# A change to a kernel

A Trainium2 kernel in Tile. Each change is traced through the code before it is run; then its result is given, and at the end why.

## The inputs

From the reference program:

~~~python
D_MODEL = 1024
BATCH = 1
SEQ = 256
DEPTH = 1
HEAD_DIM = 64
CONV_WIDTH = D_MODEL // 4
RET_WIDTH = D_MODEL // 4
ATT_WIDTH = D_MODEL // 2
MIX_WIDTH = CONV_WIDTH + RET_WIDTH + ATT_WIDTH
RET_HEADS = RET_WIDTH // HEAD_DIM
ATT_HEADS = ATT_WIDTH // HEAD_DIM
CONV_K = 31
RET_CHUNK = 128
MOBA_BLOCK = 256
MOBA_TOPK = 3
Q_CHUNK = 32
RMS_EPS = 1e-6
LN_EPS = 1e-5
NEG = -1e30
IN_SIZES = (CONV_WIDTH, CONV_WIDTH, CONV_WIDTH,
            RET_WIDTH, RET_WIDTH, RET_WIDTH, RET_WIDTH,
            ATT_WIDTH, ATT_WIDTH, ATT_WIDTH, ATT_WIDTH)
IN_WIDTH = sum(IN_SIZES)
SPLIT_POINTS = tuple(int(s) for s in np.cumsum(IN_SIZES)[:-1])
kernel_name = "hymba_conv_retention_moba_hybrid"
_drawn_inputs = setup_inputs
def setup_inputs(seed: int = 0) -> dict:
    key = jax.random.key(seed)
    ks = jax.random.split(key, 12)
    f32 = jnp.float32
    x = jax.random.normal(ks[0], (BATCH, SEQ, D_MODEL), f32)
    norm_g = 1.0 + 0.05 * jax.random.normal(ks[1], (DEPTH, D_MODEL), f32)
    w_in = jax.random.normal(ks[2], (DEPTH, D_MODEL, IN_WIDTH), f32) * D_MODEL ** -0.5
    conv_w = jax.random.normal(ks[3], (DEPTH, CONV_K, CONV_WIDTH), f32) * CONV_K ** -0.5
    conv_b = 0.02 * jax.random.normal(ks[4], (DEPTH, CONV_WIDTH), f32)
    conv_ln_g = 1.0 + 0.05 * jax.random.normal(ks[5], (DEPTH, CONV_WIDTH), f32)
    conv_ln_b = 0.02 * jax.random.normal(ks[6], (DEPTH, CONV_WIDTH), f32)
    conv_pw_w = jax.random.normal(ks[7], (DEPTH, CONV_WIDTH, CONV_WIDTH), f32) * CONV_WIDTH ** -0.5
    conv_pw_b = 0.02 * jax.random.normal(ks[8], (DEPTH, CONV_WIDTH), f32)
    w_out = jax.random.normal(ks[9], (DEPTH, MIX_WIDTH, D_MODEL), f32) * MIX_WIDTH ** -0.5
    final_g = 1.0 + 0.05 * jax.random.normal(ks[10], (D_MODEL,), f32)
    return {"x": x, "norm_g": norm_g, "w_in": w_in, "conv_w": conv_w, "conv_b": conv_b,
            "conv_ln_g": conv_ln_g, "conv_ln_b": conv_ln_b, "conv_pw_w": conv_pw_w,
            "conv_pw_b": conv_pw_b, "w_out": w_out, "final_g": final_g}
def setup_inputs(seed=0):
    import zlib
    import numpy as np
    out = dict(_drawn_inputs(seed))
    spreads = {}
    factors = {'conv_b': 8.0, 'conv_ln_g': 5.448, 'conv_ln_b': 8.0, 'conv_pw_b': 8.0}
    for name, (base, spread) in spreads.items():
        noise = np.random.default_rng([zlib.crc32(name.encode()), seed]).standard_normal(out[name].shape)
        drawn = base * np.exp(spread * noise) if base else spread * noise
        out[name] = __import__('jax').numpy.asarray(drawn.astype(out[name].dtype))
    for name, factor in factors.items():
        out[name] = (out[name] * factor).astype(out[name].dtype)
    return out
~~~

## The kernel

This version passes the check below.

~~~python
from contextlib import ExitStack
import numpy as np
import concourse.bass as bass
import concourse.tile as tile
from concourse import mybir
from concourse.masks import make_identity
from concourse._compat import with_exitstack
F32 = mybir.dt.float32
BF16 = mybir.dt.bfloat16
F32R = mybir.dt.float32r
AF = mybir.ActivationFunctionType
ALU = mybir.AluOpType
PSUM = bass.MemoryType.PSUM
P = 128
SEQ = 256
D = 1024
KC = D // P
HD = 64
TAPS = 31
RET_HEADS = 4
ATT_HEADS = 8
GW = 512
WARM = 8
RAW, PARTS = 7, 8
SPLIT_AHEAD, LOAD_AHEAD = 4, 6
ON_DVE = set(range(11))
A_VAL, A_GLU, A_GATE, R_Q, R_K, R_V, R_GATE, M_Q, M_K, M_V, M_GATE = (
    0, 256, 512, 768, 1024, 1280, 1536, 1792, 2304, 2816, 3328)
FIRST = [(A_VAL, P), (A_GLU, P), (A_VAL + P, P), (A_GLU + P, P), (R_V, 256), (R_GATE, 256)]
STEPS = ["rq0", "rk0", "rq1", "rk1", "ag0", "ag1"] + [f"mv{i}" for i in range(4)] + \
    [f"mg{i}" for i in range(4)] + ["mq0", "pw"] + [f"{a}{i}" for i in range(4) for a in ("mq", "mk")][1:]
SLOT = {"rq": R_Q, "rk": R_K, "ag": A_GATE, "mg": M_GATE, "mq": M_Q, "mk": M_K}
ROW = {"mv": M_V}
CH = 32
FILL = {"rq0": 4, "rk0": 5, "rq1": 4, "rk1": 4, "ag0": 4, "ag1": 5, "mv0": 5, "mv1": 5, "mv2": 5, "mv3": 5, "mg0": 5,
        "mg1": 5, "mg2": 6}
@with_exitstack
def hybrid(ctx: ExitStack, tc: tile.TileContext, xt, xn, wi, wo, taps, pw, fg, dec, bias, out):
    nc = tc.nc
    const = ctx.enter_context(tc.tile_pool(name="const", bufs=1))
    rawp = ctx.enter_context(tc.tile_pool(name="rawp", bufs=RAW))
    hlp = ctx.enter_context(tc.tile_pool(name="hlp", bufs=PARTS))
    work = ctx.enter_context(tc.tile_pool(name="work", bufs=2))
    psum = ctx.enter_context(tc.tile_pool(name="psum", bufs=6, space=PSUM))
    accp = ctx.enter_context(tc.tile_pool(name="accp", bufs=2, space=PSUM))
    ctx.enter_context(tc.manual_schedule())
    def bank(name):
        return psum.tile([P, 512], F32, name=name, tag="ps")
    def side(name):
        return accp.tile([P, 512], F32, name=name, tag="acc")
    w_of = lambda n: nc.const_aps.tensor(1.0, [P, n], BF16)
    p_warm = side("p_warm")
    for _ in range(WARM):
        nc.tensor.matmul(p_warm, w_of(P), w_of(512), start=True, stop=True)
    tiny = const.tile([P, 2], F32, name="tiny")
    nc.gpsimd.memset(tiny, 0.0)
    nc.scalar.activation(tiny[:, 1:2], tiny[:, 0:1], AF.Sigmoid)
    mhalf = const.tile([P, 8], F32, name="mhalf")
    nc.gpsimd.memset(mhalf, -0.5)
    ident = const.tile([P, P], F32, name="ident")
    make_identity(nc, ident)
    u = const.tile([P, 2, TAPS - 1 + SEQ], F32, name="u")
    nc.gpsimd.memset(u[:, :, :TAPS - 1], 0.0)
    units = []
    for k in range(KC):
        for i in range(2 if k < 2 else 1):
            n = GW if k < 2 else 2 * GW
            units.append((wi, k * 2 * GW + i * GW, n, f"g{k}_{i}"))
    ROWS = len(units)
    at_step, off = {}, KC * 2 * GW
    for name in STEPS:
        at_step[name] = len(units)
        if name == "pw":
            units.append((pw, 0, 512, name))
        else:
            units.append((wi, off, 2 * GW, name))
            off += 2 * GW
    WO = len(units)
    units += [(wo, h * KC * GW + 2 * i * GW, 2 * GW, f"o{h}_{i}") for i in range(4) for h in range(2)]
    raws, parts = {}, {}
    def load(j):
        src, off, n, name = units[j]
        raws[j] = rawp.tile([P, 1024], F32, name="raw_" + name, tag="raw")[:, :n]
        nc.sync.dma_start(out=raws[j], in_=src[:, off:off + n])
    def high(j):
        n, name = units[j][2:]
        hi = hlp.tile([P, 1024], F32R, name="hi_" + name, tag="hi")[:, :n]
        lo = hlp.tile([P, 1024], F32R, name="lo_" + name, tag="lo")[:, :n]
        nc.scalar.copy(out=hi, in_=raws[j])
        parts[j] = hi, lo
    def low(j):
        hi, lo = parts[j]
        eng = nc.vector if j in ON_DVE else nc.gpsimd
        eng.tensor_tensor(out=lo, in0=raws.pop(j), in1=hi.bitcast(F32), op=ALU.subtract)
    at = {"load": 0, "split": 0}
    def ahead(j):
        while at["load"] < min(len(units), j + LOAD_AHEAD + 1) or at["split"] < min(len(units), j + SPLIT_AHEAD + 1):
            if at["split"] < min(at["load"], j + SPLIT_AHEAD + 1) and at["load"] - at["split"] >= RAW - 1 or \
                    at["load"] >= min(len(units), j + LOAD_AHEAD + 1):
                high(at["split"])
                low(at["split"])
                at["split"] += 1
            else:
                load(at["load"])
                extra.get(at["load"], lambda: None)()
                at["load"] += 1
    xt_sb = const.tile([P, CH + KC * SEQ], F32, name="xt_sb", tag="xt_dec")
    xh = const.tile([P, KC, SEQ], F32R, name="xh")
    xl = const.tile([P, KC, SEQ], F32R, name="xl")
    xn_sb = const.tile([P, 2, D], F32, name="xn_sb")
    ch = const.tile([P, CH], F32, name="ch")
    cb = [ch[:, 8 + c:9 + c] for c in range(2)]
    lng = [ch[:, 10 + c:11 + c] for c in range(2)]
    lnb = [ch[:, 12 + c:13 + c] for c in range(2)]
    pwb = [ch[:, 14 + c:15 + c] for c in range(2)]
    tp = const.tile([P, 2, TAPS], F32, name="tp")
    dec_sb = const.tile([P, RET_HEADS, 384], F32, name="dec_sb", tag="xt_dec")
    bias_sb = {0: const.tile([P, 4, 384], F32, name="bias0")}
    fg_sb = const.tile([P, D], F32, name="fg_sb")
    def load_x(k):
        a, b = (0 if k == 0 else CH + k * SEQ), CH + (k + 1) * SEQ
        nc.sync.dma_start(out=xt_sb[:, a:b], in_=xt[:, a:b])
    def load_fg():
        nc.sync.dma_start(out=fg_sb, in_=bass.AP(tensor=fg.tensor, offset=fg.offset, ap=[[0, P], [1, D]]))
    def load_bias(i):
        if i:
            bias_sb[i] = const.tile([P, 4, 384], F32, name="bias1", tag="xt_dec")
        nc.sync.dma_start(out=bias_sb[i], in_=bias[:, 4 * i:4 * i + 4])
    extra = {ROWS + 1: lambda: nc.sync.dma_start(out=tp, in_=taps),
             ROWS + 3: lambda: nc.sync.dma_start(out=dec_sb, in_=dec),
             ROWS + 9: lambda: load_bias(0),
             ROWS + 13: lambda: load_bias(1),
             WO + 7: load_fg}
    def x_chunk(k):
        src, g = xt_sb[:, CH + k * SEQ:CH + (k + 1) * SEQ], xt_sb[:, k:k + 1]
        if k == 0:
            nc.vector.tensor_scalar(xh[:, k], src, g, None, op0=ALU.mult)
        else:
            nc.scalar.activation(xh[:, k], src, AF.Copy, scale=g)
        nc.vector.scalar_tensor_tensor(xl[:, k], src, g, xh[:, k].bitcast(F32), op0=ALU.mult, op1=ALU.subtract)
    def rsqrt(dst, src, n, mul, add):
        t = work.tile([P, 8], F32, name="rs_t", tag="rs_t")[:, :n]
        nc.vector.tensor_scalar(t, src, mul, add, op0=ALU.mult, op1=ALU.add)
        nc.gpsimd.tensor_tensor(out=dst, in0=t, in1=mhalf[:, :n], op=ALU.pow)
    ss = const.tile([P, 2], F32, name="ss")
    rstd = const.tile([P, 2], F32, name="rstd")
    rb_sb = const.tile([P, SEQ], F32, name="rb_sb")
    def square(b):
        junk = work.tile([P, D], BF16, name="junk", tag="junk", bufs=1)
        nc.scalar.activation(junk, xn_sb[:, b], AF.Square, accum_out=ss[:, b:b + 1])
    def mm3(p, lh, ll, rh, rl, first, last):
        nc.tensor.matmul(p, lh, rh, start=first, stop=False)
        nc.tensor.matmul(p, ll, rh, start=False, stop=False)
        return nc.tensor.matmul(p, lh, rl, start=False, stop=last)
    pa = [bank(f"p_a{i}")[:, :SEQ] for i in range(4)]
    pv = [bank("p_rv0"), side("p_rv1")]
    def first_block(k, pieces):
        for w, part in ((0, 0), (0, 1), (1, 0)):
            for i, hi, lo in pieces:
                wt, xs = lo if w else hi, xl if part else xh
                flags = dict(start=(k == 0 and w == 0 and part == 0), stop=(k == KC - 1 and w == 1))
                if i == 0:
                    for c in range(4):
                        nc.tensor.matmul(pa[c], wt[:, c * P:(c + 1) * P], xs[:, k], **flags)
                else:
                    for b in range(2):
                        nc.tensor.matmul(pv[b], xs[:, k, b * P:(b + 1) * P], wt, **flags)
    j = 0
    load_x(0)
    for k in range(KC):
        mine = [j, j + 1] if k < 2 else [j]
        for m in mine:
            load(m)
        if k < KC - 1:
            load_x(k + 1)
        if k in (3, 5):
            nc.sync.dma_start(out=xn_sb[:, k // 4], in_=xn[:, k // 4])
        high(mine[0])
        x_chunk(k)
        low(mine[0])
        for m in mine[1:]:
            high(m)
            low(m)
        if k in (5, 6):
            square(k - 5)
        if k == 6:
            rsqrt(rstd, ss, 2, 1.0 / D, 1e-6)
        if k < 2:
            for i, m in enumerate(mine):
                first_block(k, [(i, *parts.pop(m))])
        else:
            hi, lo = parts.pop(j)
            first_block(k, [(i, hi[:, i * GW:(i + 1) * GW], lo[:, i * GW:(i + 1) * GW]) for i in range(2)])
        j += len(mine)
    nc.vector.tensor_copy(out=ch, in_=xt_sb[:, :CH])
    at["load"] = at["split"] = ROWS
    ahead(ROWS - 1)
    rb = side("p_rb")
    for b in range(2):
        nc.tensor.matmul(rb[:, b * P:(b + 1) * P], rstd[:, b:b + 1].to_broadcast([P, P]), ident, start=True, stop=True)
    nc.scalar.copy(out=rb_sb, in_=rb[:, :SEQ])
    mv = const.tile([P, 2, 512], F32, name="mv")
    mgate = const.tile([P, 4, SEQ], F32, name="mgate")
    rv = const.tile([P, 2, 256], F32, name="rv")
    rgate = const.tile([P, 2, 256], F32, name="rgate")
    def slot(name, between):
        hi, lo = parts.pop(at_step[name])
        p = bank("p_" + name)[:, :SEQ]
        for k in range(KC):
            s = slice(k * P, (k + 1) * P)
            nc.tensor.matmul(p, hi[:, s], xh[:, k], start=(k == 0), stop=False)
            nc.tensor.matmul(p, hi[:, s], xl[:, k], start=False, stop=False)
        for f in between:
            f()
        for k in range(KC):
            s = slice(k * P, (k + 1) * P)
            nc.tensor.matmul(p, lo[:, s], xh[:, k], start=False, stop=(k == KC - 1))
        return p
    row_banks = {}
    def row(name, between):
        hi, lo = parts.pop(at_step[name])
        g, i = name[:2], int(name[2])
        if i == 0:
            row_banks[g] = [bank(f"p_{g}{b}") for b in range(2)]
        for w in range(2):
            if w:
                for f in between:
                    f()
            for k in (2 * i, 2 * i + 1):
                s = slice((k % 2) * GW, (k % 2 + 1) * GW)
                for part in range(2 - w):
                    for b in range(2):
                        nc.tensor.matmul(row_banks[g][b], (xl if part else xh)[:, k, b * P:(b + 1) * P],
                                         (lo if w else hi)[:, s], start=(k == 0 and w == 0 and part == 0),
                                         stop=(k == KC - 1 and w == 1))
        return row_banks[g]
    def scaled(dst, p):
        nc.vector.tensor_tensor(out=dst, in0=p, in1=rb_sb, op=ALU.mult)
    yh = const.tile([P, KC, SEQ], F32R, name="yh")
    yl = const.tile([P, KC, SEQ], F32R, name="yl")
    def put_y(c, src):
        nc.scalar.copy(out=yh[:, c], in_=src)
        nc.vector.tensor_tensor(out=yl[:, c], in0=src, in1=yh[:, c].bitcast(F32), op=ALU.subtract)
    agate = const.tile([P, 2, SEQ], F32, name="agate")
    sh = const.tile([P, 2, SEQ], F32R, name="sh")
    sll = const.tile([P, 2, SEQ], F32R, name="sll")
    acc = [const.tile([P, SEQ], F32, name=f"acc{c}") for c in range(2)]
    sums = [side(f"sums{c}")[:, :SEQ] for c in range(2)]
    todo = [(c, t) for t in range(TAPS) for c in range(2)]
    def glu(c, val, gl):
        sg = work.tile([P, SEQ], F32, name="sg", tag="sg", bufs=1)
        scaled(sg, gl)
        nc.scalar.activation(sg, sg, AF.Sigmoid)
        scaled(val, val)
        nc.vector.tensor_tensor(out=u[:, c, TAPS - 1:], in0=val, in1=sg, op=ALU.mult)
    def fill(n):
        for c, t in todo[:n]:
            w = tp[:, c, t:t + 1]
            if t == 0:
                nc.vector.tensor_scalar(sums[c], u[:, c, :SEQ], w, cb[c], op0=ALU.mult, op1=ALU.add)
            else:
                to = acc if t == TAPS - 1 else sums
                nc.vector.scalar_tensor_tensor(to[c], u[:, c, t:t + SEQ], w, sums[c],
                                               op0=ALU.mult, op1=ALU.add)
        del todo[:n]
    yn = const.tile([P, 2, 256], F32, name="yn")
    def conv_norm():
        for b in range(2):
            p = bank(f"p_ln{b}")
            for c in range(2):
                nc.tensor.transpose(p[:, c * P:(c + 1) * P], acc[c][:, b * P:(b + 1) * P], ident)
            s6 = work.tile([P, 6], F32, name="ln_s", tag="ln_s")
            mvv = work.tile([P, 2], F32, name="ln_mv", tag="ln_mv")
            rs = work.tile([P, 1], F32, name="ln_r", tag="ln_r")
            nc.vector.bn_stats(out=s6, in_=p[:, :256])
            nc.vector.bn_aggr(out=mvv, in_=s6)
            rsqrt(rs, mvv[:, 1:2], 1, 1.0, 1e-5)
            norms.append((b, p, mvv, rs))
    norms = []
    def conv_scale():
        for b, p, mvv, rs in norms:
            nc.vector.tensor_scalar(yn[:, b], p[:, :256], mvv[:, 0:1], rs, op0=ALU.subtract, op1=ALU.mult)
    def conv_back():
        for c in range(2):
            p = bank(f"p_z{c}")[:, :SEQ]
            for b in range(2):
                nc.tensor.transpose(p[:, b * P:(b + 1) * P], yn[:, b, c * P:(c + 1) * P], ident)
            nc.scalar.activation(sh[:, c], p, AF.Silu, bias=lnb[c], scale=lng[c])
            nc.scalar.activation(p, p, AF.Silu, bias=lnb[c], scale=lng[c])
            nc.vector.tensor_tensor(out=sll[:, c], in0=p, in1=sh[:, c].bitcast(F32), op=ALU.subtract)
    def conv_point():
        pwh, pwl = parts.pop(at_step["pw"])
        for c in range(2):
            p = bank(f"p_pw{c}")[:, :SEQ]
            for k in range(2):
                s = slice(k * 256 + c * P, k * 256 + (c + 1) * P)
                mm3(p, pwh[:, s], pwl[:, s], sh[:, k], sll[:, k], k == 0, k == 1)
            nc.vector.scalar_tensor_tensor(p, p, pwb[c], agate[:, c], op0=ALU.add, op1=ALU.mult)
            put_y(c, p)
    rq, rk, st = {}, {}, {}
    def heads(p, name):
        t = work.tile([P, SEQ], F32, name=name, tag=name)
        scaled(t, p)
        return t
    def ret_scores(c):
        ps = [bank(f"p_st{2 * c + a}") for a in range(2)]
        for lhs, rhs, o, n in ((slice(0, P), slice(0, SEQ), 0, 256), (slice(P, SEQ), slice(P, SEQ), 256, P)):
            for a in range(2):
                r = slice(HD * a, HD * (a + 1))
                nc.tensor.matmul(ps[a][:, o:o + n], rk[c][r, lhs], rq[c][r, rhs], start=True, stop=True)
        for a in range(2):
            h = 2 * c + a
            st[h] = work.tile([P, 384], F32, name=f"st{h}", tag="st", bufs=4)
            nc.vector.tensor_tensor(out=st[h], in0=ps[a][:, :384], in1=dec_sb[:, h], op=ALU.mult)
    yr = const.tile([P, 2, 256], F32, name="yr")
    rets = []
    def ret_values():
        for b in range(2):
            p = bank(f"p_ro{b}")
            for h in range(RET_HEADS):
                hs = slice(h * HD, (h + 1) * HD)
                nc.tensor.matmul(p[:, hs], st[h][:, b * P:(b + 1) * P], rv[:, 0, hs], start=True, stop=(b == 0))
                if b:
                    nc.tensor.matmul(p[:, hs], st[h][:, SEQ:], rv[:, 1, hs], start=False, stop=True)
            mv_ = work.tile([P, RET_HEADS, 2], F32, name="gn_mv", tag="gn_mv")
            s6 = {}
            for h in range(RET_HEADS):
                hs = slice(h * HD, (h + 1) * HD)
                s6[h] = work.tile([P, 6], F32, name="gn_s", tag="gn_s", bufs=4)
                nc.vector.bn_stats(out=s6[h], in_=p[:, hs])
            for h in range(RET_HEADS):
                nc.vector.bn_aggr(out=mv_[:, h], in_=s6[h])
            rs = work.tile([P, RET_HEADS], F32, name="gn_r", tag="gn_r")
            rsqrt(rs, mv_[:, :, 1], RET_HEADS, 1.0, 1e-5)
            g3 = rgate[:, b].rearrange("p (h d) -> p h d", d=HD)
            nc.gpsimd.tensor_tensor(out=g3, in0=g3, in1=rs[:, :, None].to_broadcast([P, RET_HEADS, HD]), op=ALU.mult)
            p3 = p[:, :256].rearrange("p (h d) -> p h d", d=HD)
            nc.vector.tensor_tensor(out=p3, in0=p3, in1=mv_[:, :, 0:1].to_broadcast([P, RET_HEADS, HD]),
                                    op=ALU.subtract)
            rets.append(p)
    def ret_back():
        for b, p in enumerate(rets):
            nc.vector.tensor_tensor(out=yr[:, b], in0=p[:, :256], in1=rgate[:, b], op=ALU.mult)
        for c in range(2):
            p = bank(f"p_yr{c}")[:, :SEQ]
            for b in range(2):
                nc.tensor.transpose(p[:, b * P:(b + 1) * P], yr[:, b, c * P:(c + 1) * P], ident)
            put_y(2 + c, p)
    mq, mk, pt, pr = {}, {}, {}, {}
    def scores(hp):
        ps = [bank(f"p_sc{hp}{a}") for a in range(2)]
        for lhs, n, o in ((slice(P, 256), 256, 0), (slice(0, P), P, 256)):
            for a in range(2):
                r = slice(HD * a, HD * (a + 1))
                nc.tensor.matmul(ps[a][:, o:o + n], mq[hp][r, lhs], mk[hp][r, :n], start=True, stop=True)
        soft = []
        for a in range(2):
            h = 2 * hp + a
            pr[h] = work.tile([P, 384], F32, name="pr", tag="st", bufs=4)
            mn = work.tile([P, 2], F32, name="mn", tag="mn", bufs=4)
            sm = work.tile([P, 2], F32, name="sm", tag="sm", bufs=4)
            halves = ((1, slice(0, 256)), (0, slice(256, 384)))
            for b, s in halves:
                nc.vector.tensor_tensor_reduce(ps[a][:, s], ps[a][:, s], bias_sb[h // 4][:, h % 4, s], -0.125, 3.0e38,
                                               ALU.add, ALU.min, mn[:, b:b + 1])
                nc.scalar.activation(ps[a][:, s], ps[a][:, s], AF.Exp, bias=mn[:, b:b + 1], scale=-1.0,
                                     accum_out=sm[:, b:b + 1])
            soft.append((pr[h], ps[a], sm, halves))
        for p, e, sm, halves in soft:
            ri = work.tile([P, 2], F32, name="ri", tag="ri", bufs=4)
            nc.vector.reciprocal(ri, sm)
            for b, s in halves:
                nc.vector.tensor_scalar(p[:, s], e[:, s], ri[:, b:b + 1], None, op0=ALU.mult)
    def turn(hp):
        for a in range(2):
            h = 2 * hp + a
            p = bank(f"p_pt{h}")
            for o, s in ((0, 256), (P, 0), (256, P)):
                nc.tensor.transpose(p[:, o:o + P], pr[h][:, s:s + P], ident)
            pt[h] = work.tile([P, 384], F32, name="pt", tag="pt", bufs=3)
            (nc.scalar.copy if a else nc.vector.tensor_copy)(out=pt[h], in_=p[:, :384])
    def values(hp):
        p = bank(f"p_o{hp}")[:, :SEQ]
        for part in range(2):
            for a in range(2):
                h = 2 * hp + a
                hs, r = slice(h * HD, (h + 1) * HD), slice(HD * a, HD * (a + 1))
                if part == 0:
                    nc.tensor.matmul(p[r], mv[:, 0, hs], pt[h][:, :256], start=True, stop=False)
                else:
                    nc.tensor.matmul(p[r, P:], mv[:, 1, hs], pt[h][:, 256:], start=False, stop=True)
        nc.vector.tensor_tensor(out=p, in0=p, in1=mgate[:, hp], op=ALU.mult)
        put_y(4 + hp, p)
    first, mid, then = {}, {}, {}
    def plan(table, name, f, *args):
        table.setdefault(name, []).append(lambda: f(*args))
    def after(name, n):
        order = [s for s in STEPS if s != "pw"] + [f"o{k}" for k in range(4)]
        return order[order.index(name) + n]
    for c in range(2):
        plan(mid, after(f"rk{c}", 1), ret_scores, c)
    plan(mid, "mv0", ret_values)
    plan(then, "mv2", ret_back)
    plan(then, "mg3", conv_norm)
    plan(then, "mq0", conv_scale)
    plan(mid, "mk0", conv_back)
    plan(mid, "mk0", lambda: nc.scalar.activation(tiny[:, 1:2], tiny[:, 0:1], AF.Exp))
    plan(mid, "mk1", conv_point)
    for hp in range(4):
        k = f"mk{hp}"
        plan(mid, after(k, 1), scores, hp)
        plan(mid, after(k, 3), turn, hp)
        plan(mid, after(k, 4), values, hp)
    glu(0, pa[0], pa[1])
    glu(1, pa[2], pa[3])
    for b in range(2):
        nc.scalar.activation(rgate[:, b], pv[b][:, 256:], AF.Silu, scale=rstd[:, b:b + 1])
        nc.scalar.activation(rv[:, b], pv[b][:, :256], AF.Copy, scale=rstd[:, b:b + 1])
    for name in STEPS:
        g, i = name[:2], name[-1]
        ahead(at_step[name])
        for f in first.get(name, ()):
            f()
        between = mid.get(name, ())
        if g == "pw":
            for f in between:
                f()
        elif g in ROW:
            ps = row(name, between)
            if i == "3":
                for b in range(2):
                    nc.scalar.activation(mv[:, b], ps[b], AF.Copy, scale=rstd[:, b:b + 1])
        else:
            p = slot(name, between)
            if g in ("ag", "mg"):
                t = (agate if g == "ag" else mgate)[:, int(i)]
                scaled(t, p)
                nc.scalar.activation(t, t, AF.Silu)
            else:
                {"rq": rq, "rk": rk, "mq": mq, "mk": mk}[g][int(i)] = heads(p, g)
        for f in then.get(name, ()):
            f()
        fill(FILL.get(name, 0))
    ss2 = const.tile([P, 2, 3], F32, name="ss2")
    ps = {}
    def out_part(half, b, c0, k):
        p = ps[half, b, c0]
        n = p.shape[1]
        hi, lo = parts[WO + 2 * (k // 2) + half]
        c0 += (k % 2) * GW
        s = slice(b * P, (b + 1) * P)
        mm3(p, yh[:, k, s], yl[:, k, s], hi[:, c0:c0 + n], lo[:, c0:c0 + n], k == 0, k == KC - 1)
    keys = [(half, b, c0, n) for b in range(2) for half in range(2)
            for c0, n in (((0, 256), (256, 256)) if half and b else ((0, 512),))]
    for half, b, c0, n in keys:
        ps[half, b, c0] = (side if half and b else bank)(f"p_out{half}{b}{c0}")[:, :n]
    for k in range(4):
        ahead(WO + 2 * k)
        for half, b, c0, _ in keys[:2]:
            out_part(half, b, c0, k)
        for f in mid.get(f"o{k}", ()):
            f()
        for half, b, c0, _ in keys[2:]:
            out_part(half, b, c0, k)
        for f in then.get(f"o{k}", ()):
            f()
    for b in range(2):
        rs = slice(b * P, (b + 1) * P)
        pieces = [key for key in ps if key[1] == b]
        t = work.tile([P, 2], F32, name="fin_t", tag="fin_t")
        r = work.tile([P, 1], F32, name="fin_r", tag="fin_r")
        yg = work.tile([P, 768], F32, name="yg", tag="yg", bufs=1)
        early = 768 if b else GW
        if b == 0:
            for k in range(4, 7):
                for half, _, c0 in pieces:
                    out_part(half, b, c0, k)
        for i, (half, _, c0) in enumerate(pieces):
            for k in range(4 if b else 7, 8):
                out_part(half, b, c0, k)
            p = ps[half, b, c0]
            n = p.shape[1]
            cs = slice(half * GW + c0, half * GW + c0 + n)
            y = xn_sb[:, b, cs]
            now, old = t[:, i % 2:i % 2 + 1], t[:, 1 - i % 2:2 - i % 2]
            nc.vector.tensor_tensor(out=y, in0=p, in1=y, op=ALU.add)
            if cs.stop <= early:
                nc.gpsimd.tensor_tensor(out=yg[:, cs], in0=y, in1=fg_sb[:, cs], op=ALU.mult)
            if i != 2:
                junk = work.tile([P, D], BF16, name="junk", tag="junk", bufs=1)
                nc.scalar.activation(junk[:, :n], y, AF.Square, accum_out=ss2[:, b, i:i + 1])
            if i == 0:
                nc.vector.tensor_scalar(now, ss2[:, b, 0:1], 1.0 / D, 1e-6, op0=ALU.mult, op1=ALU.add)
            elif i == 1:
                nc.vector.scalar_tensor_tensor(now, ss2[:, b, i:i + 1], 1.0 / D, old, op0=ALU.mult, op1=ALU.add)
            else:
                sq = work.tile([P, 256], F32, name="sq", tag="sq", bufs=1)
                nc.vector.tensor_tensor_reduce(sq, y, y, 1.0 / D, old, ALU.mult, ALU.add, now)
        nc.gpsimd.tensor_tensor(out=r, in0=now, in1=mhalf[:, :1], op=ALU.pow)
        o = xn_sb[:, b]
        nc.vector.scalar_tensor_tensor(o[:, early:], o[:, early:], r, fg_sb[:, early:], op0=ALU.mult, op1=ALU.mult)
        nc.sync.dma_start(out=out[rs, early:], in_=o[:, early:])
        cs = slice(0, 256 if b else GW)
        nc.scalar.activation(o[:, cs], yg[:, cs], AF.Copy, scale=r)
        nc.scalar.dma_start(out=out[rs, cs], in_=o[:, cs])
        if b:
            nc.vector.tensor_scalar(o[:, 256:early], yg[:, 256:early], r, None, op0=ALU.mult)
            nc.sync.dma_start(out=out[rs, 256:early], in_=o[:, 256:early])
def _constants():
    h = np.arange(RET_HEADS, dtype=np.float64)
    log_g = np.log1p(-np.exp2(-5.0 - h))
    j = np.arange(P)[:, None]
    i = np.arange(SEQ)[None, :]
    diff = np.concatenate([i - j, (i - j)[:, :P]], axis=1).astype(np.float64)
    dec = np.where(diff >= 0, np.exp(log_g[:, None, None] * np.maximum(diff, 0.0)), 0.0) * HD ** -0.5
    p = np.arange(P)[:, None]
    d = np.concatenate([P + p - np.arange(SEQ)[None, :], p - np.arange(P)[None, :]], axis=1).astype(np.float64)
    slopes = 8.0 * 2.0 ** (-8.0 * (np.arange(ATT_HEADS) + 1.0) / ATT_HEADS)
    bias = -slopes[:, None] * np.where(d >= 0, d, 1e35)[:, None, :]
    return (np.ascontiguousarray(dec.transpose(1, 0, 2).astype(np.float32)), bias.astype(np.float32))
def kernel(x, norm_g, w_in, conv_w, conv_b, conv_ln_g, conv_ln_b, conv_pw_w, conv_pw_b, w_out, final_g):
    import concourse.bacc as _bacc
    from concourse.bass_utils import run_bass_kernel_spmd as _run
    f = lambda a: np.ascontiguousarray(np.asarray(a))
    x2 = f(x)[0]
    w3 = f(w_in)[0].reshape(KC, P, -1).transpose(1, 0, 2)
    groups = [FIRST]
    for name in STEPS:
        if name[:2] in SLOT:
            groups.append([(SLOT[name[:2]] + int(name[2]) * P, P)])
        elif name[-1] == "0" and name[:2] in ROW:
            groups.append([(ROW[name[:2]], GW)])
    wi = np.concatenate(
        [np.concatenate([w3[:, :, a:a + n] for a, n in g], axis=2).reshape(P, -1) for g in groups], axis=1)
    wo3 = f(w_out)[0].reshape(KC, P, D).transpose(1, 0, 2)
    wo = np.concatenate([wo3[:, :, h * GW:(h + 1) * GW].reshape(P, -1) for h in range(2)], axis=1)
    by_part = lambda a: f(a)[0].reshape(-1, P).T
    chan = np.concatenate([by_part(norm_g), by_part(conv_b), by_part(conv_ln_g), by_part(conv_ln_b),
                           by_part(conv_pw_b), np.zeros((P, 16), np.float32)], axis=1)
    dec, bias = _constants()
    arrays = {
        "xt": np.concatenate([chan, x2.reshape(SEQ, KC, P).transpose(2, 1, 0).reshape(P, -1)], axis=1),
        "xn": x2.reshape(2, P, D).transpose(1, 0, 2),
        "wi": wi,
        "wo": wo,
        "taps": f(conv_w)[0].reshape(TAPS, 2, P).transpose(2, 1, 0),
        "pw": f(conv_pw_w)[0].reshape(2, P, 256).transpose(1, 0, 2).reshape(P, -1),
        "fg": f(final_g),
        "dec": dec,
        "bias": bias,
    }
    arrays = {"in_" + k: np.ascontiguousarray(v) for k, v in arrays.items()}
    nc = _bacc.Bacc("TRN2", target_bir_lowering=False, num_devices=1)
    args = [nc.dram_tensor(k, v.shape, mybir.dt.from_np(v.dtype), kind="ExternalInput").ap()
            for k, v in arrays.items()]
    args.append(nc.dram_tensor("out_0", (SEQ, D), F32, kind="ExternalOutput").ap())
    with tile.TileContext(nc, schedule_with_timeline_sim=True) as tc:
        hybrid(tc, *args)
    r = _run(nc, [arrays], core_ids=[0])
    return r.results[0]["out_0"].reshape(1, SEQ, D)
~~~

## The check

Each version is built for the chip and then run in the instruction-level simulator with its race detector on. The run must end, and the outputs must be finite and agree with the reference within bounds. A version can fail by a data race, a semaphore race, a deadlock, NaN or inf, wrong values, a read of memory that it has not written, or a refusal by the build. The simulator fills memory that was never written with NaN and refuses most reads of bytes that still belong to an earlier tile. Tile gives a tile its slot at its first write; tiles of one tag take their slots in the order in which the code first writes them, while other ready work may be reordered; a deadlock over slots is found when the kernel is built.

## Change 1, to the kernel above

~~~diff
--- before.py
+++ after.py
@@ -20,10 +20,10 @@
 RET_HEADS = 4
 ATT_HEADS = 8
 GW = 512
-WARM = 8
+WARM = 7
 RAW, PARTS = 7, 8
 SPLIT_AHEAD, LOAD_AHEAD = 4, 6
-ON_DVE = set(range(11))
+ON_DVE = set(range(10))
 A_VAL, A_GLU, A_GATE, R_Q, R_K, R_V, R_GATE, M_Q, M_K, M_V, M_GATE = (
     0, 256, 512, 768, 1024, 1280, 1536, 1792, 2304, 2816, 3328)
 FIRST = [(A_VAL, P), (A_GLU, P), (A_VAL + P, P), (A_GLU + P, P), (R_V, 256), (R_GATE, 256)]
@@ -62,10 +62,10 @@
     u = const.tile([P, 2, TAPS - 1 + SEQ], F32, name="u")
     nc.gpsimd.memset(u[:, :, :TAPS - 1], 0.0)
     units = []
+    CUTS = [(0, 256, 1024)] + [(0, 1024)] * (KC - 1)
     for k in range(KC):
-        for i in range(2 if k < 2 else 1):
-            n = GW if k < 2 else 2 * GW
-            units.append((wi, k * 2 * GW + i * GW, n, f"g{k}_{i}"))
+        for a, b in zip(CUTS[k], CUTS[k][1:]):
+            units.append((wi, k * 2 * GW + a, b - a, f"g{k}_{a}"))
     ROWS = len(units)
     at_step, off = {}, KC * 2 * GW
     for name in STEPS:
@@ -117,8 +117,8 @@
     dec_sb = const.tile([P, RET_HEADS, 384], F32, name="dec_sb", tag="xt_dec")
     bias_sb = {0: const.tile([P, 4, 384], F32, name="bias0")}
     fg_sb = const.tile([P, D], F32, name="fg_sb")
-    def load_x(k):
-        a, b = (0 if k == 0 else CH + k * SEQ), CH + (k + 1) * SEQ
+    def load_x(k0, k1):
+        a, b = (0 if k0 == 0 else CH + k0 * SEQ), CH + k1 * SEQ
         nc.sync.dma_start(out=xt_sb[:, a:b], in_=xt[:, a:b])
     def load_fg():
         nc.sync.dma_start(out=fg_sb, in_=bass.AP(tensor=fg.tensor, offset=fg.offset, ap=[[0, P], [1, D]]))
@@ -156,41 +156,40 @@
     pv = [bank("p_rv0"), side("p_rv1")]
     def first_block(k, pieces):
         for w, part in ((0, 0), (0, 1), (1, 0)):
-            for i, hi, lo in pieces:
+            for a, hi, lo in pieces:
                 wt, xs = lo if w else hi, xl if part else xh
                 flags = dict(start=(k == 0 and w == 0 and part == 0), stop=(k == KC - 1 and w == 1))
-                if i == 0:
-                    for c in range(4):
-                        nc.tensor.matmul(pa[c], wt[:, c * P:(c + 1) * P], xs[:, k], **flags)
-                else:
+                n = wt.shape[1]
+                for c in range(a // P, min(4, (a + n) // P)):
+                    nc.tensor.matmul(pa[c], wt[:, c * P - a:(c + 1) * P - a], xs[:, k], **flags)
+                if a + n > GW:
                     for b in range(2):
-                        nc.tensor.matmul(pv[b], xs[:, k, b * P:(b + 1) * P], wt, **flags)
+                        nc.tensor.matmul(pv[b], xs[:, k, b * P:(b + 1) * P], wt[:, n - GW:], **flags)
     j = 0
-    load_x(0)
+    load_x(0, 1)
     for k in range(KC):
-        mine = [j, j + 1] if k < 2 else [j]
+        mine = list(range(j, j + len(CUTS[k]) - 1))
         for m in mine:
             load(m)
-        if k < KC - 1:
-            load_x(k + 1)
-        if k in (3, 5):
-            nc.sync.dma_start(out=xn_sb[:, k // 4], in_=xn[:, k // 4])
+        if k in (0, 2, 4):
+            load_x(k + 1, min(k + 3, KC))
+        if k in (4, 6):
+            nc.sync.dma_start(out=xn_sb[:, k // 6], in_=xn[:, k // 6])
+        if k:
+            x_chunk(k)
         high(mine[0])
-        x_chunk(k)
+        if k == 0:
+            x_chunk(k)
         low(mine[0])
         for m in mine[1:]:
             high(m)
             low(m)
-        if k in (5, 6):
-            square(k - 5)
-        if k == 6:
+        if k in (6, 7):
+            square(k - 6)
+        if k == 7:
             rsqrt(rstd, ss, 2, 1.0 / D, 1e-6)
-        if k < 2:
-            for i, m in enumerate(mine):
-                first_block(k, [(i, *parts.pop(m))])
-        else:
-            hi, lo = parts.pop(j)
-            first_block(k, [(i, hi[:, i * GW:(i + 1) * GW], lo[:, i * GW:(i + 1) * GW]) for i in range(2)])
+        for m, a in zip(mine, CUTS[k]):
+            first_block(k, [(a, *parts.pop(m))])
         j += len(mine)
     nc.vector.tensor_copy(out=ch, in_=xt_sb[:, :CH])
     at["load"] = at["split"] = ROWS
~~~

### Trace

1. The diff, hunk by hunk.
 - `WARM` 8 to 7: one warm-up matmul fewer into `p_warm` (tag `acc`). `ON_DVE` shrinks from units 0..10 to 0..9.
 - `CUTS` replaces the halving of k = 0 and 1: k = 0 is cut at 0/256/1024, and every other k is one 1024-wide unit. `units` and `ROWS` change.
 - `load_x(k)` becomes `load_x(k0, k1)`, a column range of `xt_sb` (tag `xt_dec`).
 - `first_block` takes a column offset `a` and splits the work over `pa[0..3]` and `pv[0..1]` by width.
 - The k loop: `mine` comes from `CUTS`, `load_x` runs at k in (0, 2, 4), `xn_sb` loads at 4 and 6, `x_chunk` goes ahead of `high` for k > 0, `square` runs at 6 and 7, and `rsqrt` at 7.

2. Unit counts. k = 0 gives (0,256) and (256,1024), widths 256 and 768. k = 1..7 gives seven units of 1024. So `ROWS` = 9, where it was 2+2+6 = 10. The DRAM offsets are `k * 2 * GW + a`: 0 and 256 for k = 0, 1024 for k = 1, and 7168 to 8192 for k = 7. The step units begin at `off = KC * 2 * GW` = 8192, so the coverage of `wi` is complete. The `j` walk gives `mine` = [0,1], [2], ..., [8], ending at j = 9 = `ROWS`, which is what `at["load"] = at["split"] = ROWS` assumes.

3. Does `ON_DVE` still match? Units 0..9 are the nine first-block units plus rq0. Before, 0..10 were ten units plus rq0. The same units go to VectorE; rk0 onward goes to GpSimd. All operands of the subtract are in SBUF, so GpSimd would be legal in any case.

4. Slots of `raw`, `hi` and `lo`. Each tile is [P, 1024], sliced to `n`; 768 fits. In the loop every `load(m)` is followed by its own `high` and `low`, and `parts.pop(m)` then serves `first_block`. At most two raw tiles are outstanding against 7 slots, and two hi/lo pairs against 8. In `ahead(8)`, loads run to unit 14 and splits to unit 12, so the loads outstanding stay within `RAW`. `hi` and `lo` then hold four units (9..12). No slot cycle appears.

5. `first_block` at k = 0, piece a = 0, n = 256: `range(0, min(4, 2))` gives c = 0, 1 with slices 0:128 and 128:256. `a + n > GW` is 256 > 512, false. Piece a = 256, n = 768: `range(2, min(4, 8))` gives c = 2, 3, with slices 2·128−256 = 0:128 and 128:256. Then 1024 > 512 holds, and `wt[:, n - GW:]` is 256:768, width 512, absolute columns 512:1024. Those are the R_V and R_GATE columns, as `FIRST` orders them.

6. `first_block` at k = 1..7: a = 0, n = 1024, c = 0..3, slices 0:512, and `wt[:, 512:]` for `pv`. The shapes match: `pa[c]` is [128, 256] from lhsT [128, 128] and rhs [128, 256]; `pv[b]` is [128, 512], one full bank.

7. Do the flags survive? `start` is true only for k = 0, w = 0, part = 0, once per `pa[c]` and once per `pv[b]`, since the two pieces touch disjoint targets. The Trainium skill's PSUM page says a first matmul clears has_written over the whole 2 KiB bank on the quadrants written. Each target here owns its own bank, so no other group's bits are cleared. `stop` falls on k = 7, w = 1, the last pass for every target.

8. Warm-up. `p_warm` still gets seven matmuls, each with `start=True`, and nothing reads its values. `pv[1]` takes the other `acc` slot. Nothing is affected.

9. `xn_sb` and the statistics. k = 4 loads `k // 6` = 0 and k = 6 loads index 1. `square(0)` runs at k = 6 and `square(1)` at k = 7, each after its load in program order. `rsqrt(rstd, ss, 2, ...)` at k = 7 comes after both. `rstd` is first read by the `rb` matmuls after the loop. That closes.

10. Order of `x_chunk` against `high`. For k > 0, `x_chunk(k)` writes `xh[:, k]` on ScalarE and `xl[:, k]` on VectorE, then `high` writes `hi`. These are different tiles, and both are written before `first_block(k)` reads them. At k = 0 the former order is kept: `high`, `x_chunk`, `low`.

11. Now the coverage of `xt_sb`, which has 32 + 8·256 = 2080 columns. Who writes each chunk before `x_chunk(k)` reads it?
 - `load_x(0, 1)`: a = 0, b = 32 + 256 = 288. Header and chunk 0.
 - k = 0: `load_x(1, min(3, 8))`: 288 to 32 + 768 = 800. Chunks 1 and 2.
 - k = 2: `load_x(3, 5)`: 800 to 1312. Chunks 3 and 4.
 - k = 4: `load_x(5, min(7, 8))` = `load_x(5, 7)`: 1312 to 1824. Chunks 5 and 6.
 - k = 6 is absent from `(0, 2, 4)`.
 So columns 1824..2080, chunk 7, have no load.

12. Is chunk 7 written elsewhere? The only other names on tag `xt_dec` are `dec_sb` and `bias1`, with their own DMAs issued later, through `extra` at units 12 and 22. They are different tiles in the slot, first written after the loop, and hold other data. The former loop called `load_x(k + 1)` for every k < 7, and k = 6 supplied chunk 7; that call is gone. The `min(k + 3, KC)` clamp never acts at k = 0, 2 or 4.

13. Is chunk 7 read? At k = 7, `if k: x_chunk(k)` sets `src = xt_sb[:, 1824:2080]`. `nc.scalar.activation(xh[:, k], src, AF.Copy, scale=g)` reads it on ScalarE, and the VectorE `scalar_tensor_tensor` reads it again for `xl`. `g` is `xt_sb[:, 7:8]`, in the header, written by the first load. The read of `src` is therefore of 256 columns on all 128 partitions that nothing wrote. The bytes belong to the first tile in that slot of a `bufs=1` pool, so they carry the simulator's NaN fill.

14. Consequence if the read is let through: `xh[:, 7]` and `xl[:, 7]` are NaN, the k = 7 matmuls put NaN in `pa[0..3]` and `pv`, and every later `slot` and `row` reads `xh[:, 7]` too. NaN would reach the outputs. This holds on every schedule.

15. Remaining place: `nc.vector.tensor_copy(out=ch, in_=xt_sb[:, :CH])` reads the header, written by `load_x(0, 1)`, and stays ahead of the `dec_sb` load in code order. Sound.

16. Weighing. The regrouped weights, flags, slots and statistics all close. The one fault is certain: chunk 7 of `xt_sb` is read at k = 7 with no load behind it. The first event is the read of never-written memory; NaN in the results is its follow-on. The forecast is a failure by an unwritten read, with NaN as the nearest alternative label.

Verdict before the run: it reads memory that it has not written, or goes out of bounds (chance of passing: 2 in 100).

### Result

The version read memory that it had not written, or went out of bounds.

~~~text
RuntimeError: Attempt to read data for sbuf tensor xt_sb_95 (id: 10) accessed memory that's uninitialized
~~~

## Trying a fix

Steps 11 to 13 found this fault: the message's `xt_sb_95` is the tile `xt_sb`, whose columns 1824 to 2080 have no load when `x_chunk(7)` reads them. The repair must supply a load of columns 1824 to 2080 before `x_chunk(7)` reads them; admitting k = 6 to the tuple does so through the existing clamp.

~~~diff
--- before.py
+++ after.py
@@ -172,5 +172,5 @@
         for m in mine:
             load(m)
-        if k in (0, 2, 4):
+        if k in (0, 2, 4, 6):
             load_x(k + 1, min(k + 3, KC))
         if k in (4, 6):
~~~

At k = 6 the call becomes `load_x(7, min(9, 8))`, columns 1824 to 2080, so the four grouped loads and the first one cover all 2080 columns once, each ahead of its reader in code order. No tile or slot is added. The load precedes `dec_sb` on tag `xt_dec`. What remains is a second fault hidden behind the first, in the regrouped pieces or the changed order; the trace found these sound. Chance of passing: 92 in 100.

The patched version passed the check.

The run confirms that the k = 6 call closes the uncovered range of `xt_sb` and that no further fault shows in the regrouped pieces; the patched version was not run on a chip. The patch cures the fault, and the one order it needs is that the readers of chunk 7 on ScalarE and VectorE follow its load. It keeps the change except that chunk 7 again has its own load, issued at k = 6. No run tested the other hunks alone.

## Why change 1 failed

The deciding rule comes from the check: a ScalarE or VectorE read of float32 SBUF data that nothing wrote is refused. Before the change, `load_x(k + 1)` under `if k < KC - 1` gave every chunk after the first its load one trip ahead of its reader. By the code a chip would be harmed too (not run): whatever stood in those bytes would be used as the last 128 input features in the projections.

The trace in hindsight. The forecast was right, and by the true cause. Step 11 decided it by listing the column range of every `load_x` call; steps 12 and 13 closed it by ruling out another writer and naming the readers. One statement is false: step 14, "every later `slot` and `row` reads `xh[:, 7]` too". Every `slot` does, but `row` reads only `for k in (2 * i, 2 * i + 1)`, so among the rows only `mv3` reads chunk 7; `mv0` to `mv2` read chunks 0 to 5 and share its banks. The result settles that the unwritten read stops the run before the NaN of step 14 is reported. The patched version leaves the regrouped `first_block`, `ROWS` and flags of steps 2 to 7 as they are, and it passed.

To carry over. When per-chunk loads are merged into fewer, wider ones, write out the column range of every call for every trip and check that their union covers every column that is read, each ahead of its reader; a clamp such as `min(k + 3, KC)` that never acts suggests that the last range falls short.
